# A change to a kernel

A Trainium2 kernel in Tile for eight cores. Each change is traced through the code before it is run; then its result is given, and at the end why.

## The inputs

From the reference program:

~~~python
D_MODEL = 1024
BATCH = 1
SEQ = 256
DEPTH = 2
GRID_W = 64
CTX_LEN = 256
HEAD_DIM = 64
ATTN_WIDTH = D_MODEL // 2
RET_WIDTH = D_MODEL // 4
POOL_WIDTH = D_MODEL // 4
ATTN_Q_HEADS = ATTN_WIDTH // HEAD_DIM
ATTN_KV_HEADS = 2
ATTN_GROUP = ATTN_Q_HEADS // ATTN_KV_HEADS
KV_WIDTH = ATTN_KV_HEADS * HEAD_DIM
RET_HEADS = RET_WIDTH // HEAD_DIM
POOL_WINDOWS = (2, 4, 8, 16)
POOL_GROUP = POOL_WIDTH // len(POOL_WINDOWS)
MIX_WIDTH = ATTN_WIDTH + RET_WIDTH + POOL_WIDTH
IN_WIDTH = ATTN_WIDTH + 2 * KV_WIDTH + 4 * RET_WIDTH + POOL_WIDTH
Q_BLOCK = 128
RET_CHUNK = 128
ROPE_THETA = 10000.0
D_FF = ((8 * D_MODEL // 3 + 127) // 128) * 128
N_EXPERTS = 8
TOP_K = 2
N_DENSE = (DEPTH + 1) // 2
N_MOE = DEPTH // 2
NORM_EPS = 1e-6
kernel_name = 'hybrid_attn_retention_pool_moe_dit'
_drawn_inputs = setup_float32
def setup_float32(seed: int = 0) -> dict:
    key = jax.random.key(0)
    ks = jax.random.split(key, 26)
    nrm = lambda k, shape, s: jax.random.normal(k, shape, jnp.float32) * s
    base_gamma = 1.0 - 2.0 ** (-5.0 - jnp.arange(RET_HEADS, dtype=jnp.float32))
    base_logit = jnp.log(base_gamma) - jnp.log1p(-base_gamma)
    return {
        'x': nrm(ks[0], (BATCH, SEQ, D_MODEL), 1.0),
        'c': nrm(ks[1], (BATCH, D_MODEL), 1.0),
        'ctx': nrm(ks[2], (BATCH, CTX_LEN, D_MODEL), 1.0),
        'c_ctx': nrm(ks[3], (D_MODEL,), 1.0),
        'w_mod': nrm(ks[4], (DEPTH, D_MODEL, 6 * D_MODEL), 0.5 * D_MODEL ** -0.5),
        'b_mod': nrm(ks[5], (DEPTH, 6 * D_MODEL), 0.02),
        'norm_pre_mix': 1.0 + nrm(ks[6], (DEPTH, D_MODEL), 0.05),
        'norm_post_mix': 1.0 + nrm(ks[7], (DEPTH, D_MODEL), 0.05),
        'norm_pre_ffn': 1.0 + nrm(ks[8], (DEPTH, D_MODEL), 0.05),
        'norm_post_ffn': 1.0 + nrm(ks[9], (DEPTH, D_MODEL), 0.05),
        'w_in': nrm(ks[10], (DEPTH, D_MODEL, IN_WIDTH), D_MODEL ** -0.5),
        'w_out': nrm(ks[11], (DEPTH, MIX_WIDTH, D_MODEL), MIX_WIDTH ** -0.5),
        'q_norm': 1.0 + nrm(ks[12], (DEPTH, HEAD_DIM), 0.05),
        'k_norm': 1.0 + nrm(ks[13], (DEPTH, HEAD_DIM), 0.05),
        'ret_decay_logit': jnp.broadcast_to(base_logit, (DEPTH, 2, RET_HEADS)) + nrm(ks[14], (DEPTH, 2, RET_HEADS), 0.1),
        'pool_w': nrm(ks[15], (DEPTH, len(POOL_WINDOWS), POOL_GROUP, POOL_GROUP), POOL_GROUP ** -0.5),
        'pool_scale': 1.0 + nrm(ks[16], (DEPTH, POOL_WIDTH), 0.05),
        'ffn_w1': nrm(ks[17], (N_DENSE, D_MODEL, D_FF), D_MODEL ** -0.5),
        'ffn_w3': nrm(ks[18], (N_DENSE, D_MODEL, D_FF), D_MODEL ** -0.5),
        'ffn_w2': nrm(ks[19], (N_DENSE, D_FF, D_MODEL), D_FF ** -0.5),
        'moe_router': nrm(ks[20], (N_MOE, D_MODEL, N_EXPERTS), D_MODEL ** -0.5),
        'moe_w1': nrm(ks[21], (N_MOE, N_EXPERTS, D_MODEL, D_FF), D_MODEL ** -0.5),
        'moe_w3': nrm(ks[22], (N_MOE, N_EXPERTS, D_MODEL, D_FF), D_MODEL ** -0.5),
        'moe_w2': nrm(ks[23], (N_MOE, N_EXPERTS, D_FF, D_MODEL), D_FF ** -0.5),
    }
def setup_float32(seed=0):
    import zlib
    import numpy as np
    out = dict(_drawn_inputs(seed))
    spreads = {}
    factors = {'q_norm': 7.82, 'k_norm': 8.0}
    for name, (base, spread) in spreads.items():
        noise = np.random.default_rng([zlib.crc32(name.encode()), seed]).standard_normal(out[name].shape)
        drawn = base * np.exp(spread * noise) if base else spread * noise
        out[name] = __import__('jax').numpy.asarray(drawn.astype(out[name].dtype))
    for name, factor in factors.items():
        out[name] = (out[name] * factor).astype(out[name].dtype)
    return out
def setup_inputs():
    return {k: jnp.asarray(v).astype(jnp.bfloat16) for k, v in setup_float32(0).items()}
~~~

## The kernel

This version passes the check below. Parts that the changes do not touch are left out, as marked.

~~~python
import numpy as np
from concourse import bass, mybir
F32 = mybir.dt.float32
F16 = mybir.dt.float16
BF = mybir.dt.bfloat16
ACT = mybir.ActivationFunctionType
ALU = mybir.AluOpType
AX = mybir.AxisListType
EPS = 1e-6
NF = 11
def dbg(nc, name, ap):
    pass
def input_shard_spec():
    c8 = ("core_a", "core_b", "hbm")
    return {
        "ffn_w1": (None, None, c8),
        "ffn_w3": (None, None, c8),
        "ffn_w2": (None, c8, None),
        "moe_w1": (None, ("core_a", "core_b"), None, "hbm"),
        "moe_w3": (None, ("core_a", "core_b"), None, "hbm"),
        "moe_w2": (None, ("core_a", "core_b"), "hbm", None),
    }
# ... lines 23 to 39 left out
    core = np.zeros((8, 32), np.float32)
    for i in range(8):
        core[i, 0] = i % 2
        core[i, 1] = 1 - i % 2
# ... lines 44 to 53 left out
def kernel(tc, ins, outs):
# ... lines 55 to 66 left out
    with ExitStack() as es:
# ... lines 68 to 70 left out
        def T(pool, shape, dt, name, **kw):
            _n[0] += 1
            return pool.tile(shape, dt, name=f"{name}_{_n[0]}", tag=kw.pop("tag", f"{name}_{_n[0]}"), **kw)
        def PB1(shape, dt=F32, bufs=8):
            _n[0] += 1
            return ps.tile(shape, dt, name=f"pb_{_n[0]}", tag="b1", bufs=bufs)
        def gate(insts, after):
            for i in insts:
                tc.add_manual_dep(i.ins, after.ins.name, mybir.DependencyInfo(mybir.DependencyClass.Sync, mybir.DependencyReason.DATA),
                                  reason="keep the links free for the exchange before")
        def act_set(name, after=None):
            if after is None:
                return nc.scalar.preload_act_table_set(name)
            with tc.issue_after(after.ins):
                i = nc.scalar.preload_act_table_set(name)
            return i
# ... lines 87 to 89 left out
        fin = bufA[1][:].bitcast(BF).rearrange("p (r f) -> p r f", r=8)
        hR = [b[:, 0:2048].rearrange("p (m r t) -> p m r t", m=8, r=8) for b in bufA]
        partR = [b[:].rearrange("p (h r f) -> p h r f", h=2, r=8) for b in bufB]
        modA = T(main, [128, 8, 4], F32, "modA")
        modB = T(main, [128, 8, 20], F32, "modB")
        def W(slot, shape, dt, name):
            _n[0] += 1
            n = int(np.prod(shape[1:]))
            t = main.tile([128, 2816], dt, name=f"{name}_{_n[0]}", tag=f"W{slot}")
            v = t[:, 0:n]
            if len(shape) == 3:
                v = v.rearrange("p (a b) -> p a b", a=shape[1])
            return v
        mw = {}
        def mw_load(slot, which, c, after=None):
# ... lines 105 to 129 left out
        def mw_next(slots, after=None):
            for sl in slots:
                which, c = _order.pop(0)
                mw_load(sl, which, c, after)
# ... lines 134 to 141 left out
        def exchange(dst, src, acq, **kw):
            sem = cc.sems[_s[0]]
            _s[0] += 1
            inc = cc.remote_dma_broadcast_einops(dst, src, remote_sem=sem, **kw)
            cc.wait_inc(sem, inc, acquire=[acq])
        f16t = T(main, [128, 512], F16, "f16t")
        idh = f16t[:, 0:128]
# ... lines 149 to 187 left out
        def load_win(slot, l):
            ws = [W(slot + h, [128, 4, 512], BF, "win") for h in range(2)]
            rows = [ins["w_in"][l, h * 512:h * 512 + 512, :].rearrange("(k p) n -> p k n", p=128) for h in range(2)]
            ii = []
            for o, src in ((0, pid * 64), (64, 512 + kv_id * 64), (128, 1536 + r_id * 64), (192, 1792 + r_id * 64),
                           (256, 768 + r_id * 64), (320, 1024 + r_id * 64), (384, 1280 + r_id * 64), (448, 640 + kv_id * 64)):
                for h in range(2):
                    ii.append(nc.sync.dma_start(out=ws[h][:, :, o:o + 64], in_=rows[h][:, :, bass.ds(src, 64)]))
            return [ws[k // 4][:, k % 4, :] for k in range(8)], ii
# ... lines 197 to 229 left out
        wo = main.tile([128, 2, 1024], BF, name="wo", tag="wo")
# ... lines 231 to 258 left out
        def mod_blocks(w, brow, dst, nb):
            pb = PB1([128, nb], BF)
            nc.tensor.transpose(pb[:], brow[:], idb[0:nb, 0:nb])
            bT = T(early, [128, nb], F32, "bT")
            pm = PB1([128, nb, 2])
            for j in range(nb):
                for k in range(8):
                    nc.tensor.matmul(pm[:, j, :], w[k][:, j * 128:(j + 1) * 128], cTv[:, k, :], start=(k == 0), stop=(k == 7))
            nc.vector.tensor_copy(bT[:], pb[:])
            nc.vector.tensor_tensor(dst, pm[:], bT[:].unsqueeze(2).to_broadcast([128, nb, 2]), ALU.add)
# ... lines 269 to 273 left out
        def norm(t):
            junk = junks[:, t % 2, :]
            if t % 2 == 0:
                nc.scalar.activation(junk[:], xt[t][:], ACT.Square, accum_out=ss[:, t:t + 1])
            else:
                nc.vector.scalar_tensor_tensor(junk[:], xt[t][:], 1.0, xt[t][:], ALU.mult, ALU.mult, accum_out=ss[:, t:t + 1])
        def scale(t):
            nc.scalar.activation(rs[:, t:t + 1], ss[:, t:t + 1], ACT.Ln, scale=1.0 / 1024, bias=EPS)
            nc.scalar.activation(rs[:, t:t + 1], rs[:, t:t + 1], ACT.Exp, scale=-0.5)
            nc.vector.tensor_scalar(xn[t][:], xt[t][:], rs[:, t:t + 1], None, ALU.mult)
        pxT = [[None, None], [None, None]]
        def flip(v):
            for h in range(2):
                pt = PB1([128, 4, 256], F16)
                for t in range(2):
                    for k in range(4):
                        nc.tensor.transpose(pt[:, k, t * 128:t * 128 + 128], xn[2 * v + t][:, (4 * h + k) * 128:(4 * h + k + 1) * 128], idh)
                pxT[v][h] = pt
# ... lines 292 to 308 left out
        nc.vector.tensor_copy(gT[:].rearrange("p a b c -> p (a b c)"), pt[:])
        def warm(src, n):
            pw = PB1([128, 512])
            for _ in range(n):
                nc.tensor.matmul(pw[:, 0:src.shape[-1]], idh[0:src.shape[0], :], src, start=True, stop=True)
        warm(xn[3][:, 0:512], 8)
        def gain(n, l):
            return gT[:, n, l, :].unsqueeze(2).to_broadcast([128, 8, 2])
        mAv = modA[:].rearrange("p r (j v) -> p (r j) v", v=2)
        def scale_of(sc, n, l):
            a = T(main, [128, 8, 2], F32, "scale")
            nc.vector.scalar_tensor_tensor(a[:], sc, 1.0, gain(n, l), ALU.add, ALU.mult)
            return a[:]
# ... lines 322 to 331 left out
        CG, SG = [], []
# ... lines 333 to 365 left out
        DM, XM = [], []
        nc.vector.tensor_scalar(diag, rtab, 0.0, 0.125, ALU.is_equal, ALU.mult)
        def masks(l, part):
            f, b = 2 * l, 2 * l + 1
            tm = [mts[:, i, :] for i in range(3)]
            if part == 0:
                dm = T(main, [128, 512], F16, "dm")
                ta = PB1([128, 512])
# ... lines 374 to 453 left out
        Q = [project(0, v, lambda pair, t, k: hT[pair][:, k, t * 128:t * 128 + 128], ph1) for v in range(2)]
# ... lines 455 to 458 left out
        P = [next(Q[0])]
# ... lines 460 to 482 left out
        def own_rows():
            pt = PB1([128, 8, 64], BF)
            for k in range(8):
                nc.tensor.transpose(pt[:, k, :], xo[:, k * 128:(k + 1) * 128], idb[0:64, 0:64])
            for v in range(2):
                nc.vector.tensor_copy(xres[v][:], pt[:, :, v * 32:v * 32 + 32])
        def gate_of(g, n, l):
            a = T(main, [128, 8, 2], F32, "gate")
            nc.vector.tensor_tensor(a[:], g, gain(n, l), ALU.mult)
            return a[:]
        def late_mod():
            postG = {0: gate_of(mod0[:, 0, :, :], 1, 0), 1: gate_of(mod1[:, 2, :, :], 1, 1)}
            ffnA = {0: scale_of(mod0[:, 2, :, :], 2, 0), 1: scale_of(mod1[:, 4, :, :], 2, 1)}
            ffnB = {0: mod0[:, 1, :, :], 1: mod1[:, 3, :, :]}
            ffnG = {0: gate_of(mod0[:, 3, :, :], 3, 0), 1: gate_of(mod1[:, 5, :, :], 3, 1)}
            preA[1] = scale_of(mod1[:, 1, :, :], 0, 1)
            preB[1] = mod1[:, 0, :, :]
            return postG, ffnA, ffnB, ffnG
        sent = {}
        def mix(l, pair, P, pool):
            r1, sgt = P[pair]["r1"], P[pair]["sgt"]
# ... lines 504 to 510 left out
            S = []
# ... lines 512 to 531 left out
            SM = []
            keep = (lambda n: warm(hR[1][:, 0, :, :].rearrange("p r t -> p (r t)"), n)) if l == 1 else (lambda n: None)
            for kp in range(pair + 1):
                pS = PB1([128, 2, 256])
# ... lines 536 to 544 left out
            for i in range(2):
                P_ = T(pool, [128, nk * 128], F16, "P", tag=f"P{pair}{i}")
                nc.scalar.activation(P_[:], S[i], ACT.Exp, scale=r1[:, i, 0:1], bias=nb[:, i:i + 1], accum_out=zz[:, i:i + 1])
                nc.vector.reciprocal(rz[:, i:i + 1], zz[:, i:i + 1])
                D_ = T(pool, [128, 128], F16, "D", tag=f"D{pair}{i}")
# ... lines 550 to 561 left out
            vr = T(pool, [128, 2], F32, "vr", tag=f"vr{pair}")
            xc = T(pool, [128, 2, 64], F32, "xc", tag=f"xc{pair}")
            sqr = T(pool, [128, 2, 64], F32, "sqr", tag=f"sqr{pair}")
            yt = T(pool, [128, 2, 64], F16, "yt", tag=f"yt{pair}")
            nc.vector.tensor_reduce(mu[:], po[:], AX.X, ALU.add)
            keep(2)
            nc.vector.scalar_tensor_tensor(xc[:], bc(mu[:]), -1.0 / 64, po[:], ALU.mult, ALU.add)
            nc.scalar.activation(sqr[:], xc[:], ACT.Square)
            xs = T(pool, [128, 2, 2, 64], F32, "xs", tag="qsq", bufs=2)[:, 0, :, :]
            nc.vector.tensor_tensor(xs, xc[:], sgt[:], ALU.mult)
            pm = PB1([64, 256])
            for kb in range(2):
                nc.tensor.matmul(pm[:], pr[pair][:, kb, 64:128], amat[:, kb, :], start=(kb == 0), stop=(kb == 1))
            mixd = T(pool, [64, 256], F16, "mixd", tag=f"mixd{pair}")
            nc.scalar.activation(mixd[:], pm[:], ACT.Copy)
            yield
            vr_i = nc.vector.tensor_reduce(vr[:], sqr[:], AX.X, ALU.add)
            PTs = T(pool, [128, nk, 256], F16, "PTs", tag=f"PTs{pair}")
            for kp in range(nk // 2):
                pp = PB1([128, 2, 256])
                for kb in range(2):
                    for i in range(2):
                        nc.tensor.matmul(pp[:, kb, i * 128:i * 128 + 128], Ps[i][:, (2 * kp + kb) * 128:(2 * kp + kb) * 128 + 128], Ds[i][:], start=True, stop=True)
                if kp == 0:
                    nc.scalar.activation(PTs[:, 2 * kp:2 * kp + 2, :], pp[:], ACT.Copy)
                else:
                    with tc.issue_after(vr_i.ins) if l == 1 else nullcontext():
                        nc.vector.tensor_copy(PTs[:, 2 * kp:2 * kp + 2, :], pp[:])
            nc.scalar.activation(vr[:], vr[:], ACT.Ln, scale=1.0 / 64, bias=EPS)
            vx_i = nc.scalar.activation(vr[:], vr[:], ACT.Exp, scale=-0.5)
            nc.vector.tensor_tensor(yt[:], xs, bc(vr[:]), ALU.mult)
            keep(4)
            yield
            py = PB1([128, 256])
            nc.tensor.matmul(py[64:128, :], pws[:, l, :], mixd[:], start=True, stop=False)
            for i in range(2):
                nc.tensor.matmul(py[64:128, i * 128:i * 128 + 128], yt[:, i, :], idp[:], start=False, stop=(i == 1))
            nc.vector.tensor_copy(pay[64:128, :, :].rearrange("p s t -> p (s t)"), py[64:128, :])
            pvo = PB1([64, 256])
            for kb in range(nk):
                nc.tensor.matmul(pvo[:], pr[kb // 2][:, kb % 2, 320:384], PTs[:, kb, :], start=(kb == 0), stop=(kb == nk - 1))
            with tc.issue_after(vx_i.ins):
                nc.scalar.activation(pay[0:64, :, :].rearrange("p s t -> p (s t)"), pvo[:], ACT.Copy)
            dbg(nc, f"pay{l}{pair}", pay[:])
            keep(3)
            yield
            def rows(pp, m):
                nc.tensor.matmul(pp, wo[:, l, m * 128:(m + 1) * 128], pay[:], start=True, stop=True)
            send_part(pair, rows)
        def send_part(v, rows):
            part = W(12 + v, [128, 16, 128], F16, "part").rearrange("p (h s) f -> p h s f", h=2)
            sent["part"] = part
            for h in range(2):
                dst = part[:, h, :, :].rearrange("p s (m t) -> p m s t", m=4)
                for m2 in range(2):
                    pp = PB1([128, 2, 8, 32])
                    for i in range(2):
                        rows(pp[:, i, :, :], h * 4 + m2 * 2 + i)
                    if m2 == 0:
                        sent["dve"] = nc.vector.tensor_copy(dst[:, m2 * 2:m2 * 2 + 2, :, :], pp[:])
                    else:
                        sent["act"] = nc.scalar.activation(dst[:, m2 * 2:m2 * 2 + 2, :, :], pp[:], ACT.Copy)
                send_half(v, h, part[:, h, :, :])
        def send_half(v, h, src):
            exchange(partR[v][:, h, :, :], src, bufB[v][:, h * 1024:h * 1024 + 1024], rearrange="R p S f -> S p R f")
        def owned(v):
            py = PB1([128, 8, 32])
            first = None
            for h in range(2):
                for r in range(8):
                    i = nc.tensor.matmul(py[:, h * 4:h * 4 + 4, :].rearrange("p m t -> p (m t)"), idh, partR[v][:, h, r, :], start=(r == 0), stop=(r == 7))
                    first = first or i
            return py, first
        def rstd_fm(src, pool):
            sq = T(pool, [128, 8, 32], BF, "fsq", tag="fsq", bufs=2)
            nc.scalar.activation(sq[:], src, ACT.Square)
            pss = PB1([128, 32])
            for m in range(8):
                nc.tensor.matmul(pss[:], onesb[:], sq[:, m, :], start=(m == 0), stop=(m == 7))
            r = T(pool, [128, 32], F32, "frs", tag="frs", bufs=2)
            nc.scalar.activation(r[:], pss[:], ACT.Ln, scale=1.0 / 1024, bias=EPS)
            i = nc.scalar.activation(r[:], r[:], ACT.Exp, scale=-0.5)
            return r[:].unsqueeze(1).to_broadcast([128, 8, 32]), i
        def vec(a, v):
            return a[:, :, v:v + 1].to_broadcast([128, 8, 32])
        def residual(*args):
            for _ in residual_steps(*args):
                pass
        def residual_steps(res, y, G, v, pool, dst=None):
            r, _ = rstd_fm(y, pool)
            yield
            t = T(pool, [128, 8, 32], F32, "rt", tag="rt", bufs=2)
            nc.vector.tensor_tensor(t[:], y, vec(G, v), ALU.mult)
            nc.vector.tensor_tensor(t[:], t[:], r, ALU.mult)
            nc.vector.tensor_tensor(res if dst is None else dst, res, t[:], ALU.add)
        def prenorm(res, A, B, v, pool):
            r, i = rstd_fm(res, pool)
            t = T(pool, [128, 8, 32], F32, "rt", tag="rt", bufs=2)
            h = T(main, [128, 8, 32], F16, "hp", tag="hp", bufs=2)
            nc.vector.tensor_tensor(t[:], res, vec(A, v), ALU.mult)
            nc.vector.tensor_tensor(t[:], t[:], r, ALU.mult)
            sent["h"] = nc.vector.tensor_tensor(h[:], t[:], vec(B, v), ALU.add)
            sent["rstd"] = i
            return h, i
        pws = T(main, [64, 2, 64], F16, "pws")
        nc.gpsimd.tensor_scalar(idp[:], idh, corev[:, 1:2], None, ALU.mult)
        nc.gpsimd.tensor_tensor(pws[:], poolw[:], psrow[:], ALU.mult)
        nc.gpsimd.tensor_scalar(pws[:], pws[:], corev[0:64, 0:1], None, ALU.mult)
        mw_next((3, 11))
        rest = mod_rest()
        st = [mix(0, v, P, ph1) for v in range(2)]
        for n in range(3):
            next(st[0])
        P.append(next(Q[1]))
        next(st[0])
        next(rest)
        next(st[1])
        next(Q[1])
        next(rest)
        next(st[0])
        next(rest)
        next(st[1])
        next(st[0])
        next(st[0], None)
        def into_ffn(v, py):
            residual(xres[v][:], py[:], postG[0], v, early)
            h, last = prenorm(xres[v][:], ffnA[0], ffnB[0], v, early)
            exchange(hR[v], h[:], hR[v], repeat="R p m t -> S p m R t")
            return last
        for n in range(3):
            next(st[1])
        own_rows()
        postG, ffnA, ffnB, ffnG = late_mod()
        py, i = owned(0)
        mw_next((23,), i)
        next(st[1])
        next(st[1], None)
        into_ffn(0, py)
        with tc.issue_after(sent["rstd"].ins), tc.issue_after(sent["h"].ins):
            masks(1, 0)
            masks(1, 1)
        phase.__exit__(None, None, None)
        phase = tc.sbuf_pool(name="ph2", bufs=1, reuse_waits="tile")
        ph2 = phase.__enter__()
        FT = [(0, 128), (128, 128), (256, 96)]
        pps, first = {}, []
        def ffn_in(v, f, j):
            o, n = FT[f]
            if j == 0:
                pps[v, f] = PB1([128, 2, 256])
            for m in range(8):
                i = nc.tensor.matmul(pps[v, f][0:n, j, :], (fw1, fw3)[j][:, m, o:o + n], hR[v][:, m, :, :], start=(m == 0), stop=(m == 7))
                first.append(i)
        def ffn_mid(v, f, g):
            n = FT[f][1]
            sl = T(ph2, [128, 256], F32, "silu", tag="silu", bufs=2)
            last = nc.scalar.activation(sl[0:n, :], pps[v, f][0:n, 0, :], ACT.Silu)
            nc.vector.tensor_tensor(g[0:n, f, :], sl[0:n, :], pps[v, f][0:n, 1, :], ALU.mult)
            return last
        def ffn_out(v, g):
            def rows(pp, m):
                for f, (o, n) in enumerate(FT):
                    nc.tensor.matmul(pp, fw2[f][0:n, m * 128:(m + 1) * 128], g[0:n, f, :], start=(f == 0), stop=(f == 2))
            send_part(v, rows)
        gs_ = [T(ph2, [128, 3, 256], F16, "g", tag="g", bufs=2) for v in range(2)]
        with tc.manual_schedule(engines={mybir.EngineType.PE}):
            py, _ = owned(1)
            mid = residual_steps(xres[1][:], py[:], postG[0], 1, early)
            next(mid)
            next(mid, None)
            ffn_in(0, 0, 0)
            h, last = prenorm(xres[1][:], ffnA[0], ffnB[0], 1, early)
            exchange(hR[1], h[:], hR[1], repeat="R p m t -> S p m R t")
            ffn_in(0, 0, 1)
            last = act_set("silu_and_others", last)
            for f in range(1, 3):
                ffn_in(0, f, 0)
                ffn_in(0, f, 1)
            with tc.issue_after(last.ins):
                for f in range(3):
                    ffn_mid(0, f, gs_[0])
            ffn_in(1, 0, 0)
            ffn_in(1, 0, 1)
            ffn_out(0, gs_[0])
            part_i = sent["act"]
        for f in range(3):
            if f:
                ffn_in(1, f, 0)
                ffn_in(1, f, 1)
            last = ffn_mid(1, f, gs_[1])
        act_set("natural_log_exp_and_others", last)
        ffn_out(1, gs_[1])
        first = first[0]
        win[1], ii = load_win(18, 1)
        gate(ii, first)
        mw_next((0, 4), first)
        mw_next((1, 2), part_i)
        for v in range(2):
            py, _ = owned(v)
            residual(xres[v][:], py[:], ffnG[0], v, early)
            h, _ = prenorm(xres[v][:], preA[1], preB[1], v, early)
            exchange(hR[v], h[:], hR[v], repeat="R p m t -> S p m R t")
        phase.__exit__(None, None, None)
        early_cm.__exit__(None, None, None)
        phase = tc.sbuf_pool(name="ph3", bufs=1, reuse_waits="tile")
        late = phase.__enter__()
        lhs = lambda pair, t, k: hR[pair][:, k, 4 * t:4 * t + 4, :].rearrange("p r t -> p (r t)")
        Q = [project(1, v, lhs, late) for v in range(2)]
        next(Q[0])
        next(Q[0])
        P = [next(Q[0])]
        next(Q[0])
        warm(hR[0][:, 0:1, :, :].rearrange("p m r t -> p (m r t)"), 6)
        first, last = next(Q[1])
        next(Q[1])
        P.append(next(Q[1]))
        next(Q[1])
        mw_next((5, 6, 7, 8, 9, 10), first)
        for _ in mix(1, 1, P, late):
            pass
        warm(sent["part"][:, 1, 0:2, :].rearrange("p s f -> p (s f)"), 9)
        phase.__exit__(None, None, None)
        late = es.enter_context(tc.sbuf_pool(name="ph4", bufs=1, reuse_waits="tile"))
        x1 = xres[1]
        py, first = owned(1)
        mw_next((20, 21, 22), first)
        residual(x1[:], py[:], postG[1], 1, late)
        dbg(nc, "x1a", x1[:])
        h, _ = prenorm(x1[:], ffnA[1], ffnB[1], 1, late)
        plg = PB1([32, 8])
        for m in range(8):
            nc.tensor.matmul(plg[:], h[:, m, :], rout[:, m, :], start=(m == 0), stop=(m == 7))
        pay7 = T(late, [32, 1032], F16, "pay7")
        pht = [PB1([32, 4, 128], F16) for _ in range(2)]
        for m in range(8):
            nc.tensor.transpose(pht[m // 4][:, m % 4, :], h[:, m, :], idh)
        dbg(nc, "lg", plg[:])
        top = T(late, [32, 8], F32, "top")
        nc.vector.max(top[:], plg[:])
        nv0 = T(late, [32, 1], F32, "nv0")
        i = nc.vector.tensor_scalar(nv0[:], top[:, 0:1], -1.0, None, ALU.mult)
        with tc.issue_after(i.ins):
            nc.vector.tensor_copy(pay7[:, 0:512], pht[0][:].rearrange("p m f -> p (m f)"))
        msk = T(late, [32, 8], F32, "msk")
        nc.vector.tensor_scalar(msk[:], plg[:], top[:, 1:2], None, ALU.is_ge)
        ex = T(late, [32, 8], F32, "ex")
        last = nc.scalar.activation(ex[:], plg[:], ACT.Exp, bias=nv0[:])
        with tc.issue_after(last.ins):
            last = nc.scalar.activation(pay7[:, 512:1024], pht[1][:].rearrange("p m f -> p (m f)"), ACT.Copy)
        exm = T(late, [32, 8], F32, "exm")
        den = T(late, [32, 1], F32, "den")
        nc.vector.scalar_tensor_tensor(exm[:], ex[:], 1.0, msk[:], ALU.mult, ALU.mult, accum_out=den[:])
        nc.vector.reciprocal(den[:], den[:])
        gates_i = nc.vector.tensor_scalar(pay7[:, 1024:1032], exm[:], den[:], None, ALU.mult)
        exchange(hG, pay7[:], hG, repeat="R (t p) f -> S (R p) t f", sizes={"t": 2})
        P13 = []
        with tc.issue_after(gates_i.ins):
            for e in range(2):
                P13.append([PB1([128, 2, 256]) for _ in range(2)])
                for p in P13[e]:
                    nc.vector.memset(p[:], 0.0)
        idf = T(late, [128, 128], F32, "idf")
        nc.gpsimd.tensor_copy(idf[:], idh)
        diag4 = T(late, [128, 32], F32, "diag4")
        nc.gpsimd.tensor_tensor(diag4[:], idf[:, 0:32], idf[:, 32:64], ALU.add)
        nc.gpsimd.tensor_tensor(diag4[:], diag4[:], idf[:, 64:96], ALU.add)
        nc.gpsimd.tensor_tensor(diag4[:], diag4[:], idf[:, 96:128], ALU.add)
        x1p = T(late, [128, 2, 4, 32], F32, "x1p")
        nc.gpsimd.tensor_copy(x1p[:].rearrange("p h g t -> p g h t"), x1[:].rearrange("p (g h) t -> p g h t", h=2))
        px1 = PB1([128, 2, 128])
        for n in range(2):
            nc.tensor.transpose(px1[:, n, :], x1p[:, n].rearrange("p g t -> p (g t)"), idf[:])
        x1T = T(late, [128, 256], F32, "x1T")
        with tc.issue_after(last.ins):
            nc.scalar.activation(x1T[:], px1[:].rearrange("p h f -> p (h f)"), ACT.Copy)
        warm(h[:].rearrange("p m t -> p (m t)"), 18)
        gm = T(late, [128, 2, 2, 8], F32, "gm")
        for e in range(2):
            nc.vector.tensor_tensor(
                gm[:, :, e, :], hG[:, :, 1024:1032], corev[:, 2 + 8 * e:10 + 8 * e].unsqueeze(1).to_broadcast([128, 2, 8]), ALU.mult)
        gt = T(late, [128, 2, 2], F32, "gt")
        nc.vector.tensor_reduce(gt[:], gm[:], AX.X, ALU.add)
        mk = T(late, [128, 2, 2], F16, "mk")
        nc.vector.tensor_scalar(mk[:], gt[:], 0.0, None, ALU.is_gt)
        ppos = PB1([128, 3, 2])
        pf = ppos[:].rearrange("p a b -> p (a b)")
        mf = mk[:].rearrange("p a b -> p (a b)")
        nc.tensor.matmul(pf[:, 4:6], onesh[:], mf[:, 0:2], start=True, stop=False)
        nc.tensor.matmul(pf[:, 4:6], onesh[:], mf[:, 2:4], start=False, stop=True)
        nc.tensor.matmul(pf[:, 0:4], triu, mf, start=True, stop=False)
        nc.tensor.matmul(pf[:, 2:4], onesh[:], mf[:, 0:2], start=False, stop=True)
        warm(hG[:, 0, 0:256], 2)
        cnt = T(late, [1, 2], mybir.dt.int32, "cnt")
        nc.vector.tensor_scalar(cnt[:], ppos[0:1, 2, :], 1.0, None, ALU.max)
        srs = [nc.tensor.shape_register(4 + e) for e in range(2)]
        _, ns = nc.values_load_multi_w_load_instructions(
            cnt[0:1, 0:2], engines=[mybir.EngineType.PE], min_val=1, max_val=256,
            skip_runtime_bounds_check_because="a count of at most 256 tokens, held at 1 or more by the maximum above")
        nc.tensor.move_shape(srs, [[(1, n)] for n in ns])
        pos = T(late, [128, 2, 2], F32, "pos")
        nc.vector.tensor_scalar(pos[:], mk[:], -1000.0, 1000.0, ALU.mult, ALU.add)
        nc.vector.tensor_tensor(pos[:], pos[:], ppos[:, 0:2, :], ALU.add)
        sl_ = main.tile([128, 2, 1024], F16, name="sel", tag="wo")
        sel = T(late, [128, 2, 2, 256], BF, "sel")
        selg = sl_[:, 1, :].rearrange("p (e t n) -> p e t n", e=2, t=2)
        for e in range(2):
            for t in range(2):
                sel_i = nc.vector.tensor_scalar(sel[:, e, t, :], iota, pos[:, t, e:e + 1], None, ALU.is_equal)
        mw_next((14, 15, 16, 17, 12, 18, 19, 13), sel_i)
        ge = T(late, [128, NF, 2, 256], BF, "ge")
        act_set("silu_and_others", last)
        hgs = []
        for e in range(2):
            hg = T(late, [128, 8, 256], BF, "hg", tag=f"hg{e}")
            for m in range(0, 8, 2):
                pg = P13[m // 4][m // 2 % 2]
                for i in range(2):
                    for t in range(2):
                        nc.tensor.matmul(pg[:, i, :].shape_from_register(srs[e]), hG[:, t, (m + i) * 128:(m + i + 1) * 128],
                                         sel[:, e, t, :].shape_from_register(srs[e]), start=(t == 0), stop=(t == 1))
                warm(hG[:, 0, 0:256], 1)
                if m % 4 == 0:
                    hg_i = nc.vector.tensor_copy(hg[:, m:m + 2, :], pg[:])
                else:
                    nc.scalar.activation(hg[:, m:m + 2, :], pg[:], ACT.Copy)
            hgs.append(hg)
        with tc.issue_after(hg_i.ins):
            for e in range(2):
                for t in range(2):
                    nc.vector.tensor_scalar(selg[:, e, t, :], iota, pos[:, t, e:e + 1], gt[:, t, e:e + 1], ALU.is_equal, ALU.mult)
        for f in range(NF):
            for e in range(2):
                p = P13[e][f % 2]
                for j, w in enumerate(("w1", "w3")):
                    for m in range(8):
                        nc.tensor.matmul(p[:, j, :].shape_from_register(srs[e]), mw[w, m][:, e * 1408 + f * 128:e * 1408 + f * 128 + 128],
                                         hgs[e][:, m, :].shape_from_register(srs[e]), start=(m == 0), stop=(m == 7))
                s = T(late, [128, 256], F32, "es", tag="es", bufs=2)
                last = nc.scalar.activation(s[:], p[:, 0, :], ACT.Silu)
                nc.vector.tensor_tensor(ge[:, f, e, :], s[:], p[:, 1, :], ALU.mult)
        act_set("natural_log_exp_and_others", last)
        psT = PB1([128, 2, 2, 256], F16)
        for e in range(2):
            for b in range(2):
                for t in range(2):
                    nc.tensor.transpose(psT[:, e, b, t * 128:t * 128 + 128], selg[:, e, t, b * 128:b * 128 + 128], idh)
        scT = T(late, [128, 2, 2, 256], F16, "scT")
        nc.vector.tensor_copy(scT[:], psT[:])
        yT = [T(late, [128, 8, 256], BF, "yT", tag=f"hg{e}") for e in range(2)]
        yw = [W(n, [128, 2, 1024], BF, "y") for n in (23, 0)]
        y = [yw[k // 2][:, k % 2, :].rearrange("p (e b m n) -> p e b m n", e=2, b=2, m=2) for k in range(4)]
        pay8 = W(3, [128, 2048], F16, "pay8").rearrange("p (h s m t q) -> p h s m t q", h=2, s=8, m=4, t=2)
        pps = {}
        def w2(k, e):
            last = (k, e) == (3, 1)
            po = [P13[1][1], P13[0][0]] if last else [P13[e][k % 2]] * 2
            for i in range(2):
                for f in range(NF):
                    q = f * 8 + 2 * k + i
                    o, r = po[i][:, i, :].shape_from_register(srs[e]), ge[:, f, e, :].shape_from_register(srs[e])
                    nc.tensor.matmul(o, mw["w2", e * 4 + q // 22][:, (q % 22) * 128:(q % 22) * 128 + 128], r, start=(f == 0), stop=(f == NF - 1))
            if last:
                nc.vector.tensor_copy(yT[e][:, 6, :], po[0][:, 0, :])
                nc.scalar.activation(yT[e][:, 7, :], po[1][:, 1, :], ACT.Copy)
            elif e == 0:
                nc.vector.tensor_copy(yT[e][:, 2 * k:2 * k + 2, :], po[0][:])
            else:
                nc.scalar.activation(yT[e][:, 2 * k:2 * k + 2, :], po[0][:], ACT.Copy)
        def turn(k, es_):
            for e in es_:
                if len(es_) == 1:
                    pt = [PB1([128, 8, 128], BF)[:, 0:2, :] for _ in range(2)]
                else:
                    pe = PB1([128, 2, 2, 128], BF)
                    pt = [pe[:, 0], pe[:, 1]]
                for b in range(2):
                    for i in range(2):
                        nc.tensor.transpose(pt[b][:, i, :], yT[e][:, 2 * k + i, b * 128:b * 128 + 128], idb[:])
                if len(es_) == 1:
                    nc.vector.tensor_copy(y[k][:, e, 0], pt[0])
                    nc.scalar.activation(y[k][:, e, 1], pt[1], ACT.Copy)
                elif e == 0:
                    nc.vector.tensor_copy(y[k][:, e], pe[:])
                else:
                    nc.scalar.activation(y[k][:, e], pe[:], ACT.Copy)
        def scatter(k, es_):
            if k not in pps:
                pps[k] = [PB1([128, 2, 256])[:, 0, :] for _ in range(2)]
            for i in range(2):
                for e in es_:
                    for b in range(2):
                        nc.tensor.matmul(pps[k][i], y[k][:, e, b, i, :], scT[:, e, b, :], start=(e == 0 and b == 0), stop=(e == 1 and b == 1))
                if es_[-1] == 1:
                    src = pps[k][i].rearrange("p (t s q) -> p s t q", t=2, s=8)
                    dst = pay8[:, k // 2, :, k % 2 * 2 + i, :, :]
                    if i == 0:
                        nc.vector.tensor_copy(dst, src)
                    else:
                        nc.scalar.activation(dst, src, ACT.Copy)
            if k % 2 == 1 and es_[-1] == 1:
                send_half(0, k // 2, pay8[:, k // 2].rearrange("p s m t q -> p s (m t q)"))
        with tc.manual_schedule(engines={mybir.EngineType.PE}):
# ... lines 964 to 980 left out
            scatter(3, (1,))
        warm(h[:].rearrange("p m t -> p (m t)"), 11)
        py, _ = owned(0)
        sq = T(late, [128, 8, 32], BF, "lsq")
# ... lines 985 to 1006 left out
~~~

## The check

Each version is built for the chip and then run in the instruction-level simulator with its race detector on. The run must end, and the outputs must be finite and agree with the reference within bounds. A version can fail by a data race, a semaphore race, a deadlock, NaN or inf, wrong values, a read of memory that it has not written, or a refusal by the build. The simulator fills memory that was never written with NaN and refuses most reads of bytes that still belong to an earlier tile. Tile gives a tile its slot at its first write; tiles of one tag take their slots in the order in which the code first writes them, while other ready work may be reordered; a deadlock over slots is found when the kernel is built.

## Change 1, to the kernel above

~~~diff
--- before.py
+++ after.py
@@ -759,6 +759,7 @@
         for v in range(2):
             py, _ = owned(v)
             residual(xres[v][:], py[:], ffnG[0], v, early)
+            warm(sent["part"][:, 1, 0:2, :].rearrange("p s f -> p (s f)"), (8, 10)[v])
             h, _ = prenorm(xres[v][:], preA[1], preB[1], v, early)
             exchange(hR[v], h[:], hR[v], repeat="R p m t -> S p m R t")
         phase.__exit__(None, None, None)
~~~

### Trace

1. The diff has one hunk. Inside `for v in range(2)` after the second layer-0 `owned(v)` and `residual(...)`, it adds `warm(sent["part"][:, 1, 0:2, :].rearrange("p s f -> p (s f)"), (8, 10)[v])`. It touches one PSUM tile of tag "b1" per trip (8 slots), reads the tile stored in `sent["part"]`, and adds 8 and then 10 TensorE matmuls. No semaphore, exchange or DMA is added.

2. Which tile is `sent["part"]` there? `send_part` sets `sent["part"] = part`, with `part = W(12 + v, [128, 16, 128], F16, "part")`. The last call before the loop is `ffn_out(1, gs_[1])`, so v = 1 and the tag is W13. The tile has 2816 F16 columns, of which 2048 are viewed as h=2, s=8, f=128.

3. Shape check: `part[:, 1, 0:2, :]` is [128, 2, 128], and after the rearrange [128, 256]; s and f are adjacent, so the merge is legal. In `warm`, `pw = PB1([128, 512])` is F32, 2 KiB, one bank. The matmul writes `pw[:, 0:256]` with stationary `idh[0:128, :]`, F16, and a moving F16 operand of 256 columns. Both operands are F16 in SBUF, and the output is PSUM within one bank. `(8, 10)[v]` gives 8, then 10.

4. Were the bytes written? In `send_part` with h = 1, `dst = part[:, 1]` viewed as "p m s t" is filled for m 0:2 by the VectorE copy and m 2:4 by the ScalarE copy, all s and t. Columns s = 0:2 with all f = (m t) are therefore covered. Both writes precede the read in program order, so a RAW wait is tracked on both engines.

5. Does the tile still own W13 at the read? W13 has one slot per tag if the left-out `main` pool uses bufs=1. Who takes W13 next? Between `ffn_out(1)` and the loop: `load_win(18, 1)` uses W18 and W19; `mw_next((0, 4), first)` and `mw_next((1, 2), part_i)` use W0, W4, W1 and W2. None is 13. In the loop nothing calls W. Later `mix(1, 1, P, late)` calls `send_part(1, ...)`, which takes W13 anew; its first write comes after the added reads, so its slot waits for their release. The exchange also reads the old tile, and two reads do not conflict.

6. Can that later wait form a cycle? The added matmuls need only part writes, a PSUM bank and `idh`. The new W13 writer is after `project(1, ...)` and `mix(1, 1)`, which depend on `hR`, produced by this loop's exchanges. All edges run forward from the warms, so no cycle arises.

7. PSUM slots: the order of b1 first writes in a trip becomes `py` from `owned(v)`, `pss` from `rstd_fm(y)` in `residual`, `pw`, then `pss` of `prenorm`. At most `py`, two `pss` and `pw` live at once: 4 of 8 banks in a trip. By the second trip `py` of trip 0 has been read by the square and by `nc.vector.tensor_tensor(t[:], y, vec(G, v), ALU.mult)`, and is released. The preceding `ffn_out(1)` banks are released by their copies. `pw` has no reader after its matmuls, so its release depends on TensorE only. Nothing held across the loop appears: `Q` of layer 1 is created afterwards, and `pps` entries from the FFN were read by `ffn_mid`.

8. Does TensorE ordering deadlock? `manual_schedule` has closed before this point, so the engine may reorder ready work. Even in written order, trip 0 warms follow `pss` of the residual and precede `pss` of prenorm, which waits on VectorE's `res` and ScalarE's square. Those do not wait on the warms. The next `owned(1)` waits on the remote exchange of each core, sent by `ffn_out(1)` before any warm.

9. Could remote traffic alter the read buffer? The exchange destination is `partR[v]` in `bufB`, not the W13 source, so a peer core does not write it. Is the junk result consumed? No reader of `pw` exists. Do its start flags harm another group? The Trainium skill's PSUM page says `first_mm` clears bits of its whole bank over the written quadrants; `pw` owns its bank, padded to one, so open groups in other banks keep their bits.

10. NaN question: finite F16 partial sums times identity stay finite, and unwritten `pw` columns 256:512 are never read.

11. Forecast: the change adds TensorE filler only. The riskiest access is the read of the W13 `part` tile; it closes with `mw_next((1, 2), part_i)` and `load_win(18, 1)` leaving slot 13 alone until `mix(1, 1)`. A pass is expected.

Verdict before the run: it passes the check (chance of passing: 95 in 100).

### Result

The version passed the check.

## Why change 1 passed

A near version failed with a data race:

~~~text
concourse.bass_interp.WorkerRaceCondition: Worker process crashed during simulation: 1 (exit code 1), 2 (exit code 1), 3 (exit code 1), 4 (exit code 1), 5 (exit code 1), 6 (exit code 1), 7 (exit code 1), 8 (exit code 1)
Worker 1 raised bass_rust.RaceCondition: Multi-core race on bufA_2_103: prior op issued by core 0, current op issued by core 6 (detected on core 0)
WRITE(bufA_2_103) without proper synchronization with prior op READ(bufA_2_103) which is core 0 PE instruction #1156, but this WRITE is only synchronized with core 0 PE instructions through #1008.
[cut]
~~~

From that version to this one:

~~~diff
--- before.py
+++ after.py
@@ -760,5 +760,5 @@
             py, _ = owned(v)
             residual(xres[v][:], py[:], ffnG[0], v, early)
-            warm(hR[1][:, 0, :, :].rearrange("p r t -> p (r t)"), (8, 10)[v])
+            warm(sent["part"][:, 1, 0:2, :].rearrange("p s f -> p (s f)"), (8, 10)[v])
             h, _ = prenorm(xres[v][:], preA[1], preB[1], v, early)
             exchange(hR[v], h[:], hR[v], repeat="R p m t -> S p m R t")
~~~

The added matmuls read `sent["part"]`, which is the W13 tile that `send_part(1, …)` filled for `ffn_out(1, gs_[1])`. Both halves of that tile are written by local VectorE and ScalarE copies. No exchange printed has it as a destination: `send_half` only reads it as the source of the push into `partR[v]`. Its next writer is the local `send_part` in `mix(1, 1, P, late)`, so Tile orders the release.

The easy way to break it was to read a buffer that peers fill. The near version read `hR[1]`, a view of `bufA[1]`, in both trips. `exchange(hR[v], …)` pushes into every core's `hR[v]`. A peer starts its v = 1 push after its own `owned(1)`, which shows that this core sent its `ffn_out(1)` partials, and so finished its `ffn_in(1, …)` reads. It does not show that the filler matmuls are done.

The message reports a core 0 PE read, instruction #1156, against a write from core 6 synchronized only through #1008. The read is an added `warm`, since that line is all in which the two versions differ; the trip is not named. The deciding rule is that `wait_inc` orders this core's later accesses of the acquired buffer, not a peer's push after this core's reads, so a peer's push needs its own chain of order from the read.

On a chip. No chip run of this version is shown, and a pass in the simulator leaves that open.

The trace in hindsight. Steps 5 and 9 decided it: W13 gets no new owner before `mix(1, 1)`, and a peer does not write it. The pass settles the open doubts on slots, bank use and remote writes for the simulator's run. Step 5 rested in part on left-out lines, since `mw_load` and the pool's `bufs` are not printed. The trace did not trace which reads the peers' pushes into `hR[v]` wait for, the fault that the near version met; for this source that chain is not needed.

To carry over. When filler matmuls are added between receiving and sending, check whether peers push into the buffer they read, and whether data this core sends after that read orders the push; for a locally written source tile that no peer writes, check that the bytes read were written, who writes the tile next, and that this writer's wait closes no cycle.
